# A change to a kernel

A Trainium2 kernel in Tile. Each change is traced through the code before it is run; then its result is given, and at the end why.

## The inputs

From the reference program:

~~~python
D_MODEL = 1024
BATCH = 1
SEQ = 1024
DEPTH = 1
DEC_BATCH = 8
DEC_SEQ = 8
PAST_LEN = 1024
PAGE_SIZE = 128
N_META = 16
ATTN_HEADS = 4
HEAD_DIM = 64
V_DIM = 2 * HEAD_DIM
ATTN_WIDTH = ATTN_HEADS * V_DIM
CONV_WIDTH = D_MODEL - ATTN_WIDTH
QK_COLS = ATTN_HEADS * 2 * HEAD_DIM
IN_COLS = 2 * QK_COLS + ATTN_WIDTH + 3 * CONV_WIDTH
CONV_K = 3
D_FF = 2816
Q_BLOCK = 128
RMS_EPS = 1e-6
SUBLN_EPS = 1e-5
NEG_INF = -1e30
kernel_name = "hymba_diffattn_shortconv_macaron_step"
_drawn_inputs = setup_inputs
def setup_inputs(seed: int = 0) -> dict:
    key = jax.random.key(seed)
    ks = jax.random.split(key, 32)
    n_pages = PAST_LEN // PAGE_SIZE
    n_used = DEC_BATCH * n_pages
    n_pool = n_used + n_used // 4
    f32 = jnp.float32
    def nrm(k, shape, scale):
        return jax.random.normal(k, shape, f32) * scale
    def gain(k):
        return 1.0 + nrm(k, (DEPTH, D_MODEL), 0.05)
    page_table = jax.random.permutation(ks[0], n_pool)[:n_used].reshape(DEC_BATCH, n_pages).astype(jnp.int32)
    return {
        "x_prompt": nrm(ks[1], (BATCH, SEQ, D_MODEL), 1.0),
        "x_sample": nrm(ks[2], (DEC_BATCH, DEC_SEQ, D_MODEL), 1.0),
        "cache_k": nrm(ks[3], (DEPTH, n_pool, PAGE_SIZE, ATTN_HEADS, 2, HEAD_DIM), 1.0),
        "cache_v": nrm(ks[4], (DEPTH, n_pool, PAGE_SIZE, ATTN_HEADS, V_DIM), 1.0),
        "state_conv": nrm(ks[5], (DEPTH, DEC_BATCH, CONV_K - 1, CONV_WIDTH), 1.0),
        "page_table": page_table,
        "meta_tokens": nrm(ks[6], (N_META, D_MODEL), 1.0),
        "ffn1_pre_g": gain(ks[7]),
        "ffn1_w_gate": nrm(ks[8], (DEPTH, D_MODEL, D_FF), D_MODEL ** -0.5),
        "ffn1_w_up": nrm(ks[9], (DEPTH, D_MODEL, D_FF), D_MODEL ** -0.5),
        "ffn1_w_down": nrm(ks[10], (DEPTH, D_FF, D_MODEL), D_FF ** -0.5),
        "ffn1_post_g": gain(ks[11]),
        "mix_pre_g": gain(ks[12]),
        "w_in": nrm(ks[13], (DEPTH, D_MODEL, IN_COLS), D_MODEL ** -0.5),
        "lambda_q1": nrm(ks[14], (DEPTH, HEAD_DIM), 0.1),
        "lambda_k1": nrm(ks[15], (DEPTH, HEAD_DIM), 0.1),
        "lambda_q2": nrm(ks[16], (DEPTH, HEAD_DIM), 0.1),
        "lambda_k2": nrm(ks[17], (DEPTH, HEAD_DIM), 0.1),
        "subln_g": 1.0 + nrm(ks[18], (DEPTH, V_DIM), 0.05),
        "conv_w": nrm(ks[19], (DEPTH, CONV_K, CONV_WIDTH), CONV_K ** -0.5),
        "w_out": nrm(ks[20], (DEPTH, D_MODEL, D_MODEL), D_MODEL ** -0.5),
        "mix_post_g": gain(ks[21]),
        "ffn2_pre_g": gain(ks[22]),
        "ffn2_w_gate": nrm(ks[23], (DEPTH, D_MODEL, D_FF), D_MODEL ** -0.5),
        "ffn2_w_up": nrm(ks[24], (DEPTH, D_MODEL, D_FF), D_MODEL ** -0.5),
        "ffn2_w_down": nrm(ks[25], (DEPTH, D_FF, D_MODEL), D_FF ** -0.5),
        "ffn2_post_g": gain(ks[26]),
    }
def setup_inputs(seed=0):
    import zlib
    import numpy as np
    out = dict(_drawn_inputs(seed))
    spreads = {}
    factors = {'lambda_q1': 8.0, 'subln_g': 2.692, 'ffn2_post_g': 3.556}
    for name, (base, spread) in spreads.items():
        noise = np.random.default_rng([zlib.crc32(name.encode()), seed]).standard_normal(out[name].shape)
        drawn = base * np.exp(spread * noise) if base else spread * noise
        out[name] = __import__('jax').numpy.asarray(drawn.astype(out[name].dtype))
    for name, factor in factors.items():
        out[name] = (out[name] * factor).astype(out[name].dtype)
    return out
~~~

## The kernel

This version passes the check below. Parts that the changes do not touch are left out, as marked.

~~~python
import math
from contextlib import ExitStack, contextmanager, nullcontext
import concourse.bass as bass
import concourse.tile as tile
from concourse import mybir
from concourse._compat import with_exitstack
F32 = mybir.dt.float32
F32R = mybir.dt.float32r
I32 = mybir.dt.int32
AF = mybir.ActivationFunctionType
ALU = mybir.AluOpType
AX = mybir.AxisListType
P = 128
D = 1024
C = D // P
N_META, SEQ = 16, 1024
TP = N_META + SEQ
DB, DT = 8, 8
TS = DB * DT
T = TP + TS
TG = [(0, 384), (384, 768), (768, 1104)]
H, DH, DV = 4, 64, 128
FF = 2816
NF = FF // P
BLOCKS = [2] * 11
PAGE, NPG = 128, 8
LAMBDA_INIT = 0.8 - 0.6 * math.exp(-0.0)
RMS_EPS, SUBLN_EPS = 1e-6, 1e-5
BW = 1104
K_ID, K_OND, K_ONV, K_MASK, K_MNEW, K_E, K_SEL, K_SGN = 0, 128, 256, 384, 896, 1536, 1568, 1600
K_W = 1602
@with_exitstack
def hybrid_step(ctx: ExitStack, tc: tile.TileContext, ins, outs, n_pool):
    nc = tc.nc
    pool = lambda name, bufs, space=None: ctx.enter_context(
        tc.tile_pool(name=name, bufs=bufs, **({"space": space} if space else {})))
    const = pool("const", 1)
    tmp = pool("tmp", 3)
    small = pool("small", 3)
    yp = pool("yp", 1)
    hs = pool("hs", 5)
    rawp = pool("raw", 2)
    dram = pool("dram", 1, bass.MemoryType.DRAM)
    def enter_pool(name, space=bass.MemoryType.SB):
        guard = tc.tile_pool(name=name, bufs=1, space=space, reuse_waits="tile")
        return guard, guard.__enter__()
    def enter_psum(name, **banks):
        guard, p = enter_pool(name, bass.MemoryType.PSUM)
        return guard, (p, banks)
    def leave(*guards):
        for g in guards:
            g.__exit__(None, None, None)
    MIX_BANKS = {"qk": 3, "fl": 2, "po": 2, "op": 1}
    MIX = {"qk": 9, "p": 6, "at": 5, "w": 4}
    FFN_BANKS = {"mm": 4, "dn": 3, "st": 1}
    ps_guard, psum = enter_psum("ps_in", **FFN_BANKS)
    act_guard, act = enter_pool("act_in")
    w_guard, wp = enter_pool("w_in")
    sync = nc.sync
    uid = [0]
    def nm(s):
        uid[0] += 1
        return f"{s}_{uid[0]}"
    def work(dt=F32):
        return hs.tile([P, BW], dt, tag="hs", name=nm("w"))
    def raw_tile(n=1024):
        return rawp.tile([P, BW], F32, tag="raw", name=nm("raw"))[:, :n]
    W_BUFS = [10]
    def w_tile():
        return wp.tile([P, 1024], F32R, tag="w", name=nm("w"), bufs=W_BUFS[0])
    def bank(tag):
        p, banks = psum
        return p.tile([P, 512], F32, tag=tag, name=nm(tag), bufs=banks[tag])
    cst = const.tile([P, K_W], F32, name="cst")
    sync.dma_start(cst, ins["consts"])
    ident = cst[:, K_ID:K_ID + P]
    onesD = cst[:, K_OND:K_OND + P]
    onesV = cst[:, K_ONV:K_ONV + P]
    gains = const.tile([P, 6, C], F32, name="gains")
    sync.dma_start(gains, ins["gains"])
    misc = const.tile([P, 13], F32, name="misc")
    sync.dma_start(misc, ins["misc"])
    lamv = tmp.tile([P, 4, DH], F32, tag="q", name="lamv", bufs=1)
    sync.dma_start(lamv, ins["lams"].to_broadcast([P, 4, DH]))
    pt = const.tile([1, DB * NPG], I32, name="pt")
# ... lines 86 to 89 left out
    one = const.tile([1, 1], F32, name="one")
    nc.vector.memset(one, 1.0)
    sub_g = const.tile([P, 1], F32, name="sub_g")
    nc.vector.tensor_scalar(sub_g, misc[:, 12:13], 1.0 - LAMBDA_INIT, None, op0=ALU.mult)
    eps_r = const.tile([P, 1], F32, name="eps_r")
    nc.vector.memset(eps_r, RMS_EPS)
    eps_s = const.tile([P, 1], F32, name="eps_s")
    nc.vector.memset(eps_s, SUBLN_EPS)
    lt = tmp.tile([P, 2, DH], F32, tag="r", name="lt", bufs=2)
    nc.vector.tensor_tensor(lt, lamv[:, 0::2, :], lamv[:, 1::2, :], op=ALU.mult)
    ls = const.tile([P, 2], F32, name="ls")
    nc.vector.tensor_reduce(ls, lt, op=ALU.add, axis=AX.X)
    nc.scalar.activation(ls, ls, AF.Exp)
    lr = const.tile([P, 2], F32, name="lr")
    nc.vector.memset(lr[:, 0:1], 1.0)
    nc.vector.scalar_tensor_tensor(lr[:, 1:2], ls[:, 1:2], -LAMBDA_INIT, ls[:, 0:1],
                                   op0=ALU.add, op1=ALU.subtract)
    sgn = const.tile([P, 1], F32, name="sgn")
    nc.vector.scalar_tensor_tensor(sgn, cst[:, K_SGN + 1:K_SGN + 2], lr[:, 1:2],
                                   cst[:, K_SGN:K_SGN + 1], op0=ALU.mult, op1=ALU.add)
    x_spill = [dram.tile([P, C, b - a], F32, name=f"x_spill{i}") for i, (a, b) in enumerate(TG)]
    x_mid = [dram.tile([P, C, b - a], F32, name=f"x_mid{i}") for i, (a, b) in enumerate(TG)]
    qk_spill = dram.tile([8, P, 2, TP], F32, name="qk_spill")
    v_spill = dram.tile([H, P, 2, 9, DV], F32, name="v_spill")
    part_spill = [dram.tile([P, C, b - a], F32, name=f"part_spill{i}") for i, (a, b) in enumerate(TG)]
    oc_spill = dram.tile([8, P, T], F32, name="oc_spill")
    def split_unit(src, low_on):
        hi, lo = w_tile(), w_tile()
        raw = raw_tile()
        sync.dma_start(raw, src)
        nc.scalar.activation(hi, raw, AF.Copy)
        low_on.tensor_tensor(lo, raw, hi.bitcast(F32), op=ALU.subtract)
        return hi, lo
    last_pe = [None]
    def three(ps, lh, ll, rh, rl, first, last):
        nc.tensor.matmul(ps, lh, rh, start=first, stop=False)
        nc.tensor.matmul(ps, lh, rl, start=False, stop=False)
        last_pe[0] = nc.tensor.matmul(ps, ll, rh, start=False, stop=last).ins
    def in_turn(f, *args):
        with tc.issue_after(last_pe[0]):
            return f(*args)
    TMP = {"q": 1, "r": 2, "sq": 2, "ss": 3, "xr": 4}
    def temp(tag, n):
        return tmp.tile([P, 384], F32, tag=tag, name=nm(tag), bufs=TMP[tag])[:, :n]
    def rsqrt(r, ss_ps, n, eps_t, eps, load=True, on=nc.vector):
        q = temp("q", n)
        if load:
            tc.keep_in_program_order(nc.scalar.preload_act_table_set("natural_log_exp_and_others"))
        nc.scalar.activation(q, ss_ps, AF.Ln, bias=eps_t)
        nc.scalar.activation(r, q, AF.Exp, scale=-0.5)
        nc.scalar.activation(q, r, AF.Square)
        nc.vector.scalar_tensor_tensor(q, ss_ps, eps, q, op0=ALU.add, op1=ALU.mult)
        on.tensor_scalar(q, q, -0.5, 1.5, op0=ALU.mult, op1=ALU.add)
        on.tensor_tensor(r, r, q, op=ALU.mult)
        return r
    def sq_add(ss, src, first, n, on):
        if first:
            nc.scalar.activation(ss, src, AF.Square)
        else:
            s = temp("sq", n)
            nc.scalar.activation(s, src, AF.Square)
            on.tensor_tensor(ss, ss, s, op=ALU.add)
    def mean_r(r, ss, n):
        ps = bank("st")[:, :n]
        nc.tensor.matmul(ps, onesD, ss, start=True, stop=True)
        return rsqrt(r, ps, n, eps_r, RMS_EPS)
    def norm_r(i, ss):
        n = TG[i][1] - TG[i][0]
        return mean_r(const.tile([P, n], F32, tag=f"R{i}", name=nm("R"), bufs=1), ss, n)
    def act_tiles(i):
        n = TG[i][1] - TG[i][0]
        return (act.tile([P, C, n], F32R, tag=f"ah{i}", name=nm("ah")),
                act.tile([P, C, n], F32R, tag=f"al{i}", name=nm("al")))
    def y_tile(i):
        return yp.tile([P, C, TG[i][1] - TG[i][0]], F32, tag=f"y{i}", name=nm("y"))
    def split_gain(ah, al, x, c, g):
        gc = gains[:, g, c:c + 1]
        nc.scalar.activation(ah[:, c, :], x, AF.Copy, scale=gc)
        nc.vector.scalar_tensor_tensor(al[:, c, :], x, gc, ah[:, c, :].bitcast(F32), op0=ALU.mult, op1=ALU.subtract)
    AD = [1, 1, 0, 1, 1, 0, 1, 0]
    SQ = [1,0]*4
    def junction(i, y, ss, res, g_post, g_pre, dst):
        n = TG[i][1] - TG[i][0]
        xr = act.tile([P, C, n], F32, tag=f"ah{i}", name=nm("xr"), bufs=1)
        sync.dma_start(xr, res)
        r = mean_r(temp("r", n), ss, n)
        if g_pre is not None:
            ss2 = temp("ss", n)
            ah, al = act_tiles(i)
        for c in range(C):
            x = y[:, c, :]
            nc.vector.scalar_tensor_tensor(x, x, gains[:, g_post, c:c + 1], r, op0=ALU.mult, op1=ALU.mult)
            (nc.gpsimd if g_pre is not None or AD[c] else nc.vector).tensor_tensor(x, x, xr[:, c, :], op=ALU.add)
            if g_pre is not None:
                split_gain(ah, al, x, c, g_pre)
                sq_add(ss2, x, c == 0, n, nc.gpsimd if SQ[c] else nc.vector)
            elif c % 2:
                sync.dma_start(dst[:, c - 1:c + 1, :], y[:, c - 1:c + 1, :])
        if g_pre is None:
            yield None
        else:
            sync.dma_start(dst, y)
            yield ah, al
            yield norm_r(i, ss2)
    class Inputs:
        def __init__(self):
            self.of = [None] * 3
        def __getitem__(self, i):
            return self.of[i]
        def halves(self, i, gen):
            self.of[i] = next(gen)
        def rms(self, i, gen):
            self.of[i] += (next(gen),)
    def products(i, ws):
        ps = [bank("mm")[:, :TG[i][1] - TG[i][0]] for _ in ws]
        for c in range(C):
            s = slice(c * P, (c + 1) * P)
            for p_, w in zip(ps, ws):
                three(p_, w[0][:, s], w[1][:, s], a[i][0][:, c, :], a[i][1][:, c, :], c == 0, c == C - 1)
        return ps
    def meet(gens, run, n, tail):
# ... lines 211 to 224 left out
        for u in range(n):
            in_turn(run, 2, [u])
    def ffn(gens, pre, tail, w_gu, w_dn, g_post, g_pre, res, dst, fetch):
        ys = [y_tile(i) for i in range(3)]
        f0 = 0
        for b, nb in enumerate(BLOCKS):
# ... lines 231 to 234 left out
            hid = {}
            def gate(i, f, pg):
                t0, t1 = TG[i]
                g = sg[f][:, t0:t1]
                nc.vector.tensor_tensor(g, pg, a[i][2], op=ALU.mult)
                nc.scalar.activation(g, g, AF.Silu)
                nc.gpsimd.tensor_tensor(g, g, a[i][2], op=ALU.mult)
            def half(i, f, x):
                if (f, i) in hid:
                    n = TG[i][1] - TG[i][0]
                    return hid[f, i][:, x * n:(x + 1) * n]
                return hid[f][x][:, TG[i][0]:TG[i][1]]
            def up(i, f, pu):
                v = sg[f][:, TG[i][0]:TG[i][1]]
                hh, hl = half(i, f, 0), half(i, f, 1)
                nc.vector.tensor_tensor(v, v, pu, op=ALU.mult)
                nc.scalar.activation(hh, v, AF.Copy)
                nc.vector.tensor_tensor(hl, v, hh.bitcast(F32), op=ALU.subtract)
            def down(i, d):
                t0, t1 = TG[i]
                ps = bank("dn")[:, :t1 - t0]
                s = slice(d * P, (d + 1) * P)
                for f in fs:
                    three(ps, wd[f][0][:, s], wd[f][1][:, s], half(i, f, 0), half(i, f, 1), f == fs[0], f == fs[-1])
                if b == 0:
                    nc.scalar.activation(ys[i][:, d, :], ps, AF.Copy)
                else:
                    nc.vector.tensor_tensor(ys[i][:, d, :], ys[i][:, d, :], ps, op=ALU.add)
            def w_down(f):
                wd[f] = split_unit(w_dn[f * P:(f + 1) * P, :], nc.vector)
            if not last:
                todo = [(f, x) for f in fs for x in range(2)]
                if b == 0:
# ... lines 268 to 270 left out
                    pre.append(split_unit(w_gu[1, 0], nc.gpsimd))
                    def run(i, us):
                        for u, ps in zip(us, products(i, [pre[u] for u in us])):
                            f, x = head[u]
                            (gate, up)[x](i, f, ps)
# ... lines 276 to 302 left out
            def ups(i, f):
                hid[f, i] = work(F32R)
                up(i, f, products(i, [gu[f]])[0])
            def downs(i):
                n = TG[i][1] - TG[i][0]
                ss = temp("ss", n)
                for d in range(C):
                    down(i, d)
                    sq_add(ss, ys[i][:, d, :], d == 0, n, (nc.vector, nc.gpsimd)[d % 2])
                gens.append(junction(i, ys[i], ss, res[i], g_post, g_pre, dst[i]))
            def ended(i):
                if fetch:
                    nxt.halves(i, gens[i])
                else:
                    next(gens[i])
# ... lines 318 to 338 left out
        ah, al = act_tiles(i)
# ... lines 340 to 353 left out
    w_in = ins["w_in"]
    extra = yp.tile([P, 2112], F32, tag="y2", name="extra")
    qs = extra[:, 0:1024].rearrange("p (h b q) -> p h b q", h=H, b=DB)
    ks = extra[:, 1024:1344].rearrange("p (h k) -> p h k", h=H)
    o_s = extra[:, 1344:1600].rearrange("p (h b q) -> p h b q", h=H, b=DB)
    v_new = extra[:80, 1600:2112]
    nc.gpsimd.memset(extra[:, 0:1024], 0.0)
    def proj(u):
        w = split_unit(w_in[u], nc.gpsimd)
        return lambda i: products(i, [w])[0]
    def prompt_part(i):
        return TG[i][0], min(TG[i][1], TP)
    def qk_part(i, x, ps):
        nc.vector.tensor_tensor(x[:, TG[i][0]:TG[i][1]], ps, a[i][2], op=ALU.mult)
    def store(u, x):
        h = u % 4
        if u < 8:
            hl = yp.tile([P, 2, TP], F32R, tag=f"y{u % 2}", name=nm("hl"))
# ... lines 372 to 381 left out
        else:
            sync.dma_start(outs["v_t"][h], x[:, :T])
            hl = yp.tile([P, 2, 9, DV], F32R, tag=f"y{u % 2}", name=nm("hl"))
            for j0, j1, n, rows in ((0, 4, P, P), (4, 8, P, P), (8, 9, 80, N_META)):
                ps = bank("dn")
                for j in range(j0, j1):
                    nc.tensor.transpose(ps[:n, (j - j0) * P:(j - j0 + 1) * P], x[:, j * P:j * P + n], ident)
                hi, lo = hl[:rows, 0, j0:j1, :], hl[:rows, 1, j0:j1, :]
                src = ps[:rows, :(j1 - j0) * P].rearrange("p (j e) -> p j e", j=j1 - j0)
                nc.scalar.activation(hi, src, AF.Copy)
                nc.vector.tensor_tensor(lo, src, hi.bitcast(F32), op=ALU.subtract)
            nc.scalar.activation(v_new[:, h * DV:(h + 1) * DV], ps[:80, :P], AF.Copy)
            sync.dma_start(v_spill[h, :, :, 0:8, :], hl[:, :, 0:8, :].bitcast(F32))
            sync.dma_start(v_spill[h, :N_META, :, 8, :], hl[:N_META, :, 8, :].bitcast(F32))
    def load_qk(h, new, got=(), n=6):
        got = list(got)
        for x in range(len(got), n):
            u, parts = ((h, (0, 1)), (4 + h, (0, 0)), (4 + h, (1, 1)))[x % 3]
            r = slice(x // 3 * DH, (x // 3 + 1) * DH)
            t = new()
            for half, part_ in enumerate(parts):
                sync.dma_start(t[half * DH:(half + 1) * DH, :].bitcast(F32), qk_spill[u, r, part_, :])
            got.append(t)
        return got
    def load_v(h):
        t = act.tile([P, 2, 9, DV], F32R, tag="vs", name=nm("vs"), bufs=2)
        sync.dma_start(t[:, :, 0:8, :].bitcast(F32), v_spill[h, :, :, 0:8, :])
        sync.dma_start(t[:N_META, :, 8, :].bitcast(F32), v_spill[h, :N_META, :, 8, :])
        return t[:, 0], t[:, 1]
    def conv_chunk(j):
        u = wp.tile([P, TP + 2], F32, tag="u", name=nm("u"), bufs=1)
        us = tmp.tile([P, DB, 10], F32, tag="us", name=nm("us"), bufs=1)
        nc.gpsimd.memset(u[:, 0:2], 0.0)
        sync.dma_start(us[:, :, 0:2], ins["state"][j])
        taps = [misc[:, j * 3 + t:j * 3 + t + 1] for t in range(3)]
        width = lambda i: TG[i][1] - TG[i][0]
        gate = [temp("xr", width(i)) for i in range(3)]
        for unit, x in ((16 + j, 0), (20 + j, 1)):
            get = proj(unit)
            for i in range(3):
                ps, g = get(i), gate[i]
                if x == 0:
                    nc.scalar.activation(g, ps, AF.Copy)
                    nc.gpsimd.tensor_tensor(g, g, a[i][2], op=ALU.mult)
                else:
                    nc.vector.tensor_tensor(g, g, ps, op=ALU.mult)
        get = proj(12 + j)
        for i in range(3):
            T0, T1 = TG[i]
            t0, t1 = prompt_part(i)
            n = t1 - t0
            R, g = a[i][2], gate[i]
            nc.gpsimd.tensor_tensor(u[:, 2 + t0:2 + t1], g[:, :n], R[:, :n], op=ALU.mult)
            y = temp("ss", T1 - T0)
            nc.vector.tensor_scalar(y[:, :n], u[:, t0:t1], taps[0], None, op0=ALU.mult)
            for t in (1, 2):
                nc.vector.scalar_tensor_tensor(y[:, :n], u[:, t0 + t:t1 + t], taps[t], y[:, :n], op0=ALU.mult, op1=ALU.add)
            if i == 2:
                v3 = lambda ap: ap.rearrange("p (b q) -> p b q", b=DB)
                nc.vector.tensor_tensor(us[:, :, 2:10], v3(g[:, n:n + TS]), v3(R[:, n:n + TS]), op=ALU.mult)
                yy = v3(y[:, n:n + TS])
                nc.vector.tensor_scalar(yy, us[:, :, 0:8], taps[0], None, op0=ALU.mult)
                for t in (1, 2):
                    nc.vector.scalar_tensor_tensor(yy, us[:, :, t:t + 8], taps[t], yy, op0=ALU.mult, op1=ALU.add)
            nc.gpsimd.tensor_tensor(y, y, R, op=ALU.mult)
            co = temp("xr", T1 - T0)
            nc.vector.tensor_tensor(co, y, get(i), op=ALU.mult)
            sync.dma_start(oc_spill[4 + j][:, T0:T1], co)
        sync.dma_start(outs["conv_p"][j], u[:, TP:TP + 2])
        sync.dma_start(outs["conv_s"][j], us[:, :, 8:10])
    def sub_norm(po, n, dst):
        sq = temp("sq", n)
        nc.scalar.activation(sq, po, AF.Square)
        ps = bank("po")[:, :n]
        nc.tensor.matmul(ps, onesV, sq, start=True, stop=True)
        r = rsqrt(temp("r", n), ps, n, eps_s, SUBLN_EPS, load=False, on=nc.gpsimd)
        o = temp("xr", n)
        nc.vector.scalar_tensor_tensor(o, po, sub_g, r, op0=ALU.mult, op1=ALU.mult)
        sync.dma_start(dst, o)
    def prompt_jobs(h, qk):
        pairs = {}
        def scores(qi):
            (q1, kh, kl), _ = [qk[h][0][x::3] for x in range(3)], None
            rows = N_META if qi == 0 else P
            q0 = 0 if qi == 0 else N_META + (qi - 1) * P
            nk = N_META + qi * P
            npc = -(-nk // 512)
            cuts = [(nk * x // npc) // 16 * 16 for x in range(npc)] + [nk]
            p = [act.tile([P, TP], F32, tag="p", name=nm("p"), bufs=MIX["p"]) for _ in range(2)]
            mx = small.tile([P, 2, 4], F32, tag="mx", name=nm("mx"), bufs=4)
            for m in range(2):
                for x in range(npc):
                    k0, k1 = cuts[x], cuts[x + 1]
                    ps = bank("qk")[:rows, :k1 - k0]
                    lt = q1[m][:, q0:q0 + rows]
                    nc.tensor.matmul(ps, lt, kh[m][:, k0:k1], start=True, stop=False)
                    last_pe[0] = nc.tensor.matmul(ps, lt, kl[m][:, k0:k1], start=False, stop=True).ins
                    if x == npc - 1:
                        if qi == 0:
                            mk = cst[:rows, K_MASK + 384:K_MASK + 384 + rows]
                        else:
                            mk = cst[:rows, K_MASK + 512 - (k1 - k0):K_MASK + 512]
                    else:
                        mk = cst[:rows, K_MASK:K_MASK + 1].to_broadcast([rows, k1 - k0])
                    nc.vector.tensor_tensor_reduce(p[m][:rows, k0:k1], ps, mk, scale=DH ** -0.5, scalar=-3e38,
                                                   op0=ALU.add, op1=ALU.max, accum_out=mx[:rows, m, x:x + 1])
            return rows, nk, npc, p, mx
        def weights(got):
            rows, nk, npc, p, mx = got
            nm_ = small.tile([P, 2], F32, tag="nm", name=nm("nm"))
            nc.vector.tensor_reduce(nm_[:rows], mx[:rows, :, :npc], op=ALU.max, axis=AX.X, negate=True)
            sm = small.tile([P, 2], F32, tag="sm", name=nm("sm"))
            for m in (1, 0):
                nc.scalar.activation(p[m][:rows, :nk], p[m][:rows, :nk], AF.Exp, bias=nm_[:rows, m:m + 1],
                                     accum_out=sm[:rows, m:m + 1])
            nc.vector.reciprocal(sm[:rows], sm[:rows])
            nc.vector.tensor_tensor(sm[:rows], sm[:rows], lr[:rows], op=ALU.mult)
            nc.gpsimd.tensor_scalar(p[1][:rows, :nk], p[1][:rows, :nk], sm[:rows, 1:2], 1.0, op0=ALU.mult, op1=ALU.mult)
            nc.vector.scalar_tensor_tensor(p[0][:rows, :nk], p[0][:rows, :nk], sm[:rows, 0:1], p[1][:rows, :nk],
                                           op0=ALU.mult, op1=ALU.add)
            return p[0]
        def halves(pr):
            qa, qb = 2 * pr + 1, 2 * pr + 2
            lead = N_META if pr == 0 else 0
            new = lambda: act.tile([P, 1088], F32R, tag="at", name=nm("at"), bufs=MIX["at"])
# ... lines 507 to 518 left out
        def flip(aw, qi):
            pr = max(qi - 1, 0) // 2
            rows = N_META if qi == 0 else P
            if qi == 0 or (qi % 2 and pr):
                halves(pr)
            tiles = pairs[pr]
            off = 0 if qi == 0 else (N_META if pr == 0 else 0) + (qi - 1) % 2 * P
            def out(ps, j0, n, kr):
                for j in range(j0, j0 + n, 2):
                    m = min(2, j0 + n - j)
                    src = ps[:kr, (j - j0) * P:(j - j0 + m) * P].rearrange("p (j q) -> p j q", q=P)[:, :, :rows]
                    t = tiles[j // 2]
                    dh, dl = t[:kr, 0:m, off:off + rows], t[:kr, 2:2 + m, off:off + rows]
                    nc.scalar.activation(dh, src, AF.Copy)
                    nc.vector.tensor_tensor(dl, src, dh.bitcast(F32), op=ALU.subtract)
            for j0 in range(0, qi, 4):
                js = range(j0, min(j0 + 4, qi))
                ps = bank("fl")
                for j in js:
                    nc.tensor.transpose(ps[:, (j - j0) * P:(j - j0) * P + rows], aw[:rows, j * P:(j + 1) * P],
                                        ident[:rows, :rows])
                out(ps, j0, len(js), P)
            ps = bank("fl")
            nc.tensor.transpose(ps[:N_META, :rows], aw[:rows, qi * P:qi * P + N_META], ident[:rows, :rows])
            t = tiles[qi // 2]
            dh, dl = t[:N_META, qi % 2, off:off + rows], t[:N_META, 2 + qi % 2, off:off + rows]
            nc.scalar.activation(dh, ps[:N_META, :rows], AF.Copy)
            nc.vector.tensor_tensor(dl, ps[:N_META, :rows], dh.bitcast(F32), op=ALU.subtract)
            if qi and qi % 2 == 0:
                w = 272 if pr == 0 else 256
                po = bank("po")[:, :w]
                for j in range(qi + 1):
                    t, jj = tiles[j // 2], j % 2
                    kr = N_META if j == qi else P
                    vh, vl = qk[h][1]
                    three(po, vh[:kr, j, :], vl[:kr, j, :], t[:kr, jj, :w], t[:kr, 2 + jj, :w],
                          j == 0, j == qi)
                c0 = 0 if pr == 0 else N_META + pr * 256
                sub_norm(po, w, oc_spill[h][:, c0:c0 + w])
        return [(lambda _, qi=qi: scores(qi), weights, lambda aw, qi=qi: flip(aw, qi)) for qi in range(9)]
    places, paged = {}, []
    def page(pg, cache, tag):
        if tag not in places:
            t = yp.tile([P, 6, 512], F32, tag={"kp": "y0", "vp": "y1"}[tag], name=nm(tag))
            places[tag] = [t[:, n, :] for n in range(6)] + [None] * 3
        t = places[tag].pop(0)
        places[tag].append(t)
        if t is None:
            t = wp.tile([P, 512], F32, tag=tag, name=nm(tag), bufs=3)
        paged.append(sync.dma_start(t, cache[bass.ds(pg, 1)].rearrange("o p f -> (o p) f")).ins)
        return t
    def sample_jobs(b):
        vt_ = []
        def scores(_):
            p = wp.tile([P, BW], F32, tag="p", name=nm("p"), bufs=2)
            with tc.issue_after(paged[-2 * NPG - 1]) if b > 1 else nullcontext():
                pgs = [sync.value_load(pt[0:1, b * NPG + g:b * NPG + g + 1], min_val=0, max_val=n_pool - 1)
                       for g in range(NPG)]
            kt = [page(pg, ins["cache_k"], "kp") for pg in pgs]
            mx = small.tile([P, 2, 4], F32, tag="mx", name=nm("mx"), bufs=4)
            for x in range(3):
                ps = bank("sa")
                n = 512 if x < 2 else 80
                if x < 2:
                    for g in range(4):
                        for h in range(H):
                            nc.tensor.matmul(ps[32 * h:32 * h + 32, g * P:(g + 1) * P], qs[:, h, b, :],
                                             kt[4 * x + g][:, h * P:(h + 1) * P],
                                             start=True, stop=True, tile_position=(0, 32 * h))
                    mk = cst[:, K_MASK:K_MASK + 1].to_broadcast([P, n])
                else:
                    for h in range(H):
                        nc.tensor.matmul(ps[32 * h:32 * h + 32, :80], qs[:, h, b, :], ks[:, h, :],
                                         start=True, stop=True, tile_position=(0, 32 * h))
                    mk = cst[:, K_MNEW + b * 80:K_MNEW + b * 80 + 80]
                nc.vector.tensor_tensor_reduce(p[:, 512 * x:512 * x + n], ps[:, :n], mk, scale=DH ** -0.5, scalar=-3e38,
                                               op0=ALU.add, op1=ALU.max, accum_out=mx[:, 0, x:x + 1])
            vt_.extend(page(pg, ins["cache_v"], "vp") for pg in pgs)
            return p, mx
        def weights(got):
            p, mx = got
            nm_ = small.tile([P, 2], F32, tag="nm", name=nm("nm"))
            nc.vector.tensor_reduce(nm_[:, 0:1], mx[:, 0, :3], op=ALU.max, axis=AX.X, negate=True)
            sm = small.tile([P, 2], F32, tag="sm", name=nm("sm"))
            nc.scalar.activation(p[:, :1104], p[:, :1104], AF.Exp, bias=nm_[:, 0:1], accum_out=sm[:, 0:1])
            nc.vector.reciprocal(sm[:, 0:1], sm[:, 0:1])
            nc.vector.tensor_tensor(sm[:, 0:1], sm[:, 0:1], sgn, op=ALU.mult)
            comb = small.tile([P, 32], F32, tag="comb", name=nm("comb"), bufs=2)
            nc.vector.tensor_scalar(comb, cst[:, K_E:K_E + 32], sm[:, 0:1], None, op0=ALU.mult)
            ps = bank("sa")
            for j in range(9):
                kr = P if j < 8 else 80
                nc.tensor.matmul(ps[:kr, 32 * j:32 * j + 32], p[:, P * j:P * j + kr], comb, start=True, stop=True)
            at = wp.tile([P, 9, 32], F32, tag="sat", name=nm("sat"), bufs=1)
            nc.vector.tensor_copy(at[:, 0:8, :], ps[:, 0:256].rearrange("p (j q) -> p j q", q=32))
            nc.vector.tensor_copy(at[:80, 8, :], ps[:80, 256:288])
            return at
        def values(at):
            pv = bank("sa")
            for r in range(2):
                for g in range(4):
                    j = 4 * r + g
                    nc.tensor.matmul(pv[32 * g:32 * g + 32, :], at[:, j, :], vt_[j],
                                     start=(r == 0), stop=(r == 1 and g > 0), tile_position=(0, 32 * g))
            nc.tensor.matmul(pv[0:32, :], at[:80, 8, :], v_new, start=False, stop=True, tile_position=(0, 0))
            ob = wp.tile([P, 512], F32, tag="ob", name=nm("ob"), bufs=1)
            nc.scalar.activation(ob, pv, AF.Copy)
            return ob
        def gather(ob):
            ps = bank("sa")
            for h in range(H):
                nc.tensor.matmul(ps[:, h * 8:h * 8 + 8], ob[:, h * DV:(h + 1) * DV], cst[:, K_SEL + 8 * h:K_SEL + 8 * h + 8],
                                 start=True, stop=True)
            nc.vector.tensor_copy(o_s[:, :, b, :], ps[:, :32].rearrange("p (h q) -> p h q", h=H))
            if b == DB - 1:
                sub_norm(o_s.rearrange("p h b q -> p (h b q)"), 256,
                         oc_spill[0:4, :, TP:T].rearrange("h p t -> p h t"))
        return [scores, weights, values, gather]
    xq = [work() for _ in range(4)]
    pre += [split_unit(w_in[u], nc.gpsimd) for u in (2, 3)]
    def run(i, us):
        for u, ps in zip(us, products(i, [pre[u] for u in us])):
            qk_part(i, xq[u], ps)
    meet(gens, run, 4, tail)
    for u in range(12):
        if u >= 4:
            xq.append(work())
            get = proj(u)
            for i in range(3):
                qk_part(i, xq[u], get(i))
        store(u, xq[u])
    leave(w_guard, ps_guard)
    ps_guard, psum = enter_psum("ps_conv", mm=4, sa=2, po=2)
    w_guard, wp = enter_pool("w_conv")
    W_BUFS[0] = 4
    tc.keep_in_program_order(nc.scalar.preload_act_table_set("natural_log_exp_and_others"))
    running, todo = [], [sample_jobs(b) for b in range(DB)]
    def advance(running, new):
        nxt = []
        for job, got in running + [(j, None) for j in new]:
            got = job[0](got)
            if job[1:]:
                nxt.append((job[1:], got))
        return nxt
    ahead = load_qk(0, lambda: work(F32R)[:, :TP], n=5)
    for j in range(4):
        for _ in range(2):
            running = advance(running, [todo.pop(0)])
            running = advance(running, [])
        conv_chunk(j)
    while running:
        running = advance(running, [])
    leave(w_guard, act_guard, ps_guard)
    ps_guard, psum = enter_psum("ps_mix", **MIX_BANKS)
    act_guard, act = enter_pool("mix")
    w_guard, wp = enter_pool("w_mix")
    new_qk = lambda: act.tile([P, TP], F32R, tag="qk", name=nm("qk"), bufs=MIX["qk"])
    w_out = ins["w_out"]
    mc = [yp.tile([P, C, b - a_], F32R, tag=f"y{i}", name=nm("mc")) for i, (a_, b) in enumerate(TG)]
    wc, loaded = {}, [None]
    def split_mix(m, raw, chunk, lo_on):
        for i, (t0, t1) in enumerate(TG):
            hi, lo = m[i][:, chunk, :], m[i][:, 4 + chunk, :]
            nc.scalar.activation(hi, raw[:, t0:t1], AF.Copy)
            lo_on.tensor_tensor(lo, raw[:, t0:t1], hi.bitcast(F32), op=ALU.subtract)
    def half_products(ps, w, m):
        for k in range(4):
            s = slice(k * P, (k + 1) * P)
            three(ps, w[0][:, s], w[1][:, s], m[:, k, :], m[:, 4 + k, :], k == 0, k == 3)
    def conv_part(d, i):
        if not wc:
            for k in range(4):
                raw = raw_tile(T)
                sync.dma_start(raw, oc_spill[4 + k])
                split_mix(mc, raw, k, (nc.gpsimd, nc.vector)[k % 2])
        if d not in wc:
            hi, lo = [wp.tile([P, 512], F32R, tag="w", name=nm("w"), bufs=MIX["w"]) for _ in range(2)]
            raw = raw_tile(512)
            loaded[0] = sync.dma_start(raw, w_out[1, d // 2, :, d % 2 * 512:d % 2 * 512 + 512]).ins
            nc.scalar.activation(hi, raw, AF.Copy)
            nc.gpsimd.tensor_tensor(lo, raw, hi.bitcast(F32), op=ALU.subtract)
            wc[d] = hi, lo
        n = TG[i][1] - TG[i][0]
        ps = bank("op")[:, :n]
        half_products(ps, wc[d], mc[i])
        t = temp("ss", n)
        nc.scalar.activation(t, ps, AF.Copy)
        sync.dma_start(part_spill[i][:, d, :], t)
    todo = [(d, i) for d in range(C) for i in range(3)]
    qk = {0: (load_qk(0, new_qk, ahead), load_v(0))}
    jobs = [job for h in range(H) for job in prompt_jobs(h, qk)]
    for step, job in enumerate(jobs):
        if step % 9 == 4 and step // 9 + 1 < H:
            with tc.issue_after(loaded[0]):
                qk[step // 9 + 1] = load_qk(step // 9 + 1, new_qk), load_v(step // 9 + 1)
        running = advance(running, [job])
        while len(todo) * len(jobs) > 24 * (len(jobs) - step - 1):
            in_turn(conv_part, *todo.pop(0))
    while running:
        running = advance(running, [])
    leave(w_guard, act_guard, ps_guard)
    ps_guard, psum = enter_psum("ps_out", **FFN_BANKS)
    w_guard, wp = enter_pool("w_out")
    act_guard, act = enter_pool("act_out")
    W_BUFS[0] = 10
    wo = [split_unit(w_out[0, x], nc.gpsimd) for x in range(4)]
    ma = [act.tile([P, C, b - a_], F32R, tag=f"al{i}", name=nm("ma"), bufs=1) for i, (a_, b) in enumerate(TG)]
    ys = [y_tile(i) for i in range(3)]
    for y, part_ in zip(ys, part_spill):
        sync.dma_start(y, part_)
    for i, (t0, t1) in enumerate(TG):
        raw = act.tile([P, C, t1 - t0], F32, tag=f"ah{i}", name=nm("raw"), bufs=1)
# ... lines 731 to 738 left out
    def out_proj(i):
        n = TG[i][1] - TG[i][0]
        for ds in (range(0, 4), range(4, 8)):
# ... lines 742 to 746 left out
            for d, p_ in zip(ds, ps):
                y = ys[i][:, d, :]
                nc.vector.tensor_tensor(y, y, p_, op=ALU.add)
                sq_add(ss[i], y, d == 0, n, (nc.vector, nc.gpsimd)[d % 2])
        gens.append(junction(i, ys[i], ss[i], x_spill[i], G_MPOST, G_F2PRE, x_mid[i]))
    out_proj(0)
    in_turn(out_proj, 1)
    a.halves(0, gens[0])
    a.rms(0, gens[0])
    a.halves(1, gens[1])
    pre.append(split_unit(ins["w2_gu"][0, 1], nc.gpsimd))
    ffn(gens, pre, lambda: out_proj(2), ins["w2_gu"], ins["w2_dn"], G_F2POST, None, x_mid, [outs[f"y{i}"] for i in range(3)], None)
    leave(act_guard, w_guard, ps_guard)
def _launch(arrays, n_pool):
    import concourse.bacc as bacc
    nc = bacc.Bacc("TRN2", target_bir_lowering=False, num_devices=1)
    ins = {k: nc.dram_tensor(f"in_{k}", v.shape, mybir.dt.from_np(v.dtype), kind="ExternalInput").ap()
           for k, v in arrays.items()}
    shapes = {"k_t": (H, P, T), "v_t": (H, P, T), "conv_p": (4, P, 2), "conv_s": (4, P, DB, 2)}
    shapes |= {f"y{i}": (P, C, b - a) for i, (a, b) in enumerate(TG)}
    outs = {k: nc.dram_tensor(f"out_{k}", s, F32, kind="ExternalOutput").ap() for k, s in shapes.items()}
    with tile.TileContext(nc, schedule_with_timeline_sim=True) as tc:
        hybrid_step(tc, ins, outs, n_pool)
    return nc
def _lay_out(np, i):
    f = np.float32
    g = lambda a: np.ascontiguousarray(a)
    x = np.concatenate([i["meta_tokens"], i["x_prompt"][0], i["x_sample"].reshape(TS, D)], 0)
    xt = x.T.reshape(C, P, T).transpose(1, 0, 2)
    a = {f"x{n}": g(xt[:, :, t0:t1]) for n, (t0, t1) in enumerate(TG)}
    cols = lambda w: w.reshape(C, P, -1, P).transpose(2, 1, 0, 3).reshape(-1, P, 1024)
    for n, s in (("w1", "ffn1"), ("w2", "ffn2")):
        a[f"{n}_gu"] = g(np.stack([cols(i[f"{s}_w_gate"][0]), cols(i[f"{s}_w_up"][0])], 1))
        a[f"{n}_dn"] = g(i[f"{s}_w_down"][0])
    w = i["w_in"][0]
    a["w_in"] = g(cols(w))
    a["w_out"] = g(cols(i["w_out"][0]).reshape(4, 2, P, 2, 512).transpose(3, 0, 2, 1, 4).reshape(2, 4, P, 1024))
    a["gains"] = g(np.stack([i[k][0].reshape(C, P).T for k in
                             ("ffn1_pre_g", "ffn1_post_g", "mix_pre_g", "mix_post_g", "ffn2_pre_g", "ffn2_post_g")], 1))
    a["misc"] = g(np.concatenate([i["conv_w"][0].reshape(3, 4, P).transpose(2, 1, 0).reshape(P, 12),
                                  i["subln_g"][0].reshape(P, 1)], 1))
    a["lams"] = g(np.stack([i[f"lambda_{k}"][0] for k in ("q1", "k1", "q2", "k2")])[None])
    a["page_table"] = g(i["page_table"].reshape(1, DB * NPG))
    n_pool = i["cache_k"].shape[1]
    a["cache_k"] = g(i["cache_k"][0].reshape(n_pool, PAGE, H, P).transpose(0, 3, 2, 1).reshape(n_pool, P, 512))
    a["cache_v"] = g(i["cache_v"][0].reshape(n_pool, PAGE, 512))
    a["state"] = g(i["state_conv"][0].reshape(DB, 2, 4, P).transpose(2, 3, 0, 1))
    c = np.zeros((P, K_W), f)
    r = np.arange(P)
    c[:, K_ID:K_ID + P] = np.eye(P)
    c[:, K_OND:K_OND + P] = 1.0 / D
    c[:, K_ONV:K_ONV + P] = 1.0 / DV
    neg = f(-8e30)
    c[:, K_MASK + 384:K_MASK + 512] = np.where(r[None, :] <= r[:, None], 0, neg)
    q = r % 8
    for b in range(DB):
        t = np.arange(80) - 16
        ok = (t[None, :] // 8 == b) & (t[None, :] >= 0) & (t[None, :] % 8 <= q[:, None])
        c[:, K_MNEW + b * 80:K_MNEW + b * 80 + 80] = np.where(ok, 0, neg)
    used = r % 32 < 16
    hq = (r // 32) * 8 + q
    c[:, K_E:K_E + 32] = (hq[:, None] == np.arange(32)[None, :]) & used[:, None]
    for h in range(H):
        c[:, K_SEL + 8 * h:K_SEL + 8 * h + 8] = (r[:, None] % 32 == 8 * h + np.arange(8)[None, :])
    c[:, K_SGN] = r % 32 < 8
    c[:, K_SGN + 1] = (r % 32 >= 8) & used
    a["consts"] = c
    return a, n_pool
# ... lines 815 to 817 left out
    arrays, n_pool = _lay_out(np, {k: np.asarray(v) for k, v in inputs.items()})
# ... lines 819 to 822 left out
    kt = g("k_t").transpose(2, 0, 1).reshape(T, H, 2, DH)
# ... lines 824 to 831 left out
~~~

## The check

Each version is built for the chip and then run in the instruction-level simulator with its race detector on. The run must end, and the outputs must be finite and agree with the reference within bounds. A version can fail by a data race, a semaphore race, a deadlock, NaN or inf, wrong values, a read of memory that it has not written, or a refusal by the build. The simulator fills memory that was never written with NaN and refuses most reads of bytes that still belong to an earlier tile. Tile gives a tile its slot at its first write; tiles of one tag take their slots in the order in which the code first writes them, while other ready work may be reordered; a deadlock over slots is found when the kernel is built.

## Change 1, to the kernel above

~~~diff
--- before.py
+++ after.py
@@ -57,6 +57,10 @@
     act_guard, act = enter_pool("act_in")
     w_guard, wp = enter_pool("w_in")
     sync = nc.sync
+    in_order = [False]
+    def dma(dst, src):
+        ins_ = sync.dma_start(dst, src)
+        return tc.keep_in_program_order(ins_) if in_order[0] else ins_
     uid = [0]
     def nm(s):
         uid[0] += 1
@@ -116,7 +120,7 @@
     def split_unit(src, low_on):
         hi, lo = w_tile(), w_tile()
         raw = raw_tile()
-        sync.dma_start(raw, src)
+        dma(raw, src)
         nc.scalar.activation(hi, raw, AF.Copy)
         low_on.tensor_tensor(lo, raw, hi.bitcast(F32), op=ALU.subtract)
         return hi, lo
@@ -167,11 +171,17 @@
         nc.scalar.activation(ah[:, c, :], x, AF.Copy, scale=gc)
         nc.vector.scalar_tensor_tensor(al[:, c, :], x, gc, ah[:, c, :].bitcast(F32), op0=ALU.mult, op1=ALU.subtract)
     AD = [1, 1, 0, 1, 1, 0, 1, 0]
-    SQ = [1,0]*4
+    SQ = [1, 1, 0, 0, 0, 0, 0, 0]
     def junction(i, y, ss, res, g_post, g_pre, dst):
         n = TG[i][1] - TG[i][0]
-        xr = act.tile([P, C, n], F32, tag=f"ah{i}", name=nm("xr"), bufs=1)
-        sync.dma_start(xr, res)
+        if g_pre is None:
+            xr = act.tile([P, C, n], F32, tag=f"ah{i}", name=nm("xr"), bufs=1)
+            sync.dma_start(xr, res)
+            xs = [xr[:, c, :] for c in range(C)]
+        else:
+            xs = [temp("xr", n) for _ in range(C)]
+            for c in range(C):
+                sync.dma_start(xs[c], res[:, c, :])
         r = mean_r(temp("r", n), ss, n)
         if g_pre is not None:
             ss2 = temp("ss", n)
@@ -179,7 +189,7 @@
         for c in range(C):
             x = y[:, c, :]
             nc.vector.scalar_tensor_tensor(x, x, gains[:, g_post, c:c + 1], r, op0=ALU.mult, op1=ALU.mult)
-            (nc.gpsimd if g_pre is not None or AD[c] else nc.vector).tensor_tensor(x, x, xr[:, c, :], op=ALU.add)
+            (nc.gpsimd if g_pre is not None or AD[c] else nc.vector).tensor_tensor(x, x, xs[c], op=ALU.add)
             if g_pre is not None:
                 split_gain(ah, al, x, c, g_pre)
                 sq_add(ss2, x, c == 0, n, nc.gpsimd if SQ[c] else nc.vector)
@@ -400,7 +410,7 @@
             r = slice(x // 3 * DH, (x // 3 + 1) * DH)
             t = new()
             for half, part_ in enumerate(parts):
-                sync.dma_start(t[half * DH:(half + 1) * DH, :].bitcast(F32), qk_spill[u, r, part_, :])
+                dma(t[half * DH:(half + 1) * DH, :].bitcast(F32), qk_spill[u, r, part_, :])
             got.append(t)
         return got
     def load_v(h):
@@ -408,16 +418,23 @@
         sync.dma_start(t[:, :, 0:8, :].bitcast(F32), v_spill[h, :, :, 0:8, :])
         sync.dma_start(t[:N_META, :, 8, :].bitcast(F32), v_spill[h, :N_META, :, 8, :])
         return t[:, 0], t[:, 1]
+    later, ahead = [], []
+    conv_units = [x + j for j in range(4) for x in (16, 20, 12)]
+    def conv_unit():
+        if conv_units:
+            ahead.append(split_unit(w_in[conv_units.pop(0)], nc.gpsimd))
+        w = ahead.pop(0)
+        return lambda i: in_turn(products, i, [w])[0]
     def conv_chunk(j):
         u = wp.tile([P, TP + 2], F32, tag="u", name=nm("u"), bufs=1)
         us = tmp.tile([P, DB, 10], F32, tag="us", name=nm("us"), bufs=1)
         nc.gpsimd.memset(u[:, 0:2], 0.0)
-        sync.dma_start(us[:, :, 0:2], ins["state"][j])
+        dma(us[:, :, 0:2], ins["state"][j])
         taps = [misc[:, j * 3 + t:j * 3 + t + 1] for t in range(3)]
         width = lambda i: TG[i][1] - TG[i][0]
         gate = [temp("xr", width(i)) for i in range(3)]
-        for unit, x in ((16 + j, 0), (20 + j, 1)):
-            get = proj(unit)
+        for x in range(2):
+            get = conv_unit()
             for i in range(3):
                 ps, g = get(i), gate[i]
                 if x == 0:
@@ -425,7 +442,8 @@
                     nc.gpsimd.tensor_tensor(g, g, a[i][2], op=ALU.mult)
                 else:
                     nc.vector.tensor_tensor(g, g, ps, op=ALU.mult)
-        get = proj(12 + j)
+                yield
+        get = conv_unit()
         for i in range(3):
             T0, T1 = TG[i]
             t0, t1 = prompt_part(i)
@@ -446,9 +464,11 @@
             nc.gpsimd.tensor_tensor(y, y, R, op=ALU.mult)
             co = temp("xr", T1 - T0)
             nc.vector.tensor_tensor(co, y, get(i), op=ALU.mult)
-            sync.dma_start(oc_spill[4 + j][:, T0:T1], co)
-        sync.dma_start(outs["conv_p"][j], u[:, TP:TP + 2])
-        sync.dma_start(outs["conv_s"][j], us[:, :, 8:10])
+            later.append(lambda co=co, T0=T0, T1=T1: dma(oc_spill[4 + j][:, T0:T1], co))
+            if i < 2:
+                yield
+        later.append(lambda: (dma(outs["conv_p"][j], u[:, TP:TP + 2]), dma(outs["conv_s"][j], us[:, :, 8:10])))
+        yield
     def sub_norm(po, n, dst):
         sq = temp("sq", n)
         nc.scalar.activation(sq, po, AF.Square)
@@ -565,16 +585,19 @@
         places[tag].append(t)
         if t is None:
             t = wp.tile([P, 512], F32, tag=tag, name=nm(tag), bufs=3)
-        paged.append(sync.dma_start(t, cache[bass.ds(pg, 1)].rearrange("o p f -> (o p) f")).ins)
+        paged.append(dma(t, cache[bass.ds(pg, 1)].rearrange("o p f -> (o p) f")).ins)
         return t
     def sample_jobs(b):
-        vt_ = []
+        def load_k():
+            with tc.issue_after(paged[-2 * NPG - 1]) if b > 1 else nullcontext():
+                pages[b] = [sync.value_load(pt[0:1, b * NPG + g:b * NPG + g + 1], min_val=0, max_val=n_pool - 1)
+                            for g in range(NPG)]
+            kt.extend(page(pg, ins["cache_k"], "kp") for pg in pages[b])
+        def load_v():
+            vt.extend(page(pg, ins["cache_v"], "vp") for pg in pages[b])
+        kt, vt, pages = [], [], {}
         def scores(_):
             p = wp.tile([P, BW], F32, tag="p", name=nm("p"), bufs=2)
-            with tc.issue_after(paged[-2 * NPG - 1]) if b > 1 else nullcontext():
-                pgs = [sync.value_load(pt[0:1, b * NPG + g:b * NPG + g + 1], min_val=0, max_val=n_pool - 1)
-                       for g in range(NPG)]
-            kt = [page(pg, ins["cache_k"], "kp") for pg in pgs]
             mx = small.tile([P, 2, 4], F32, tag="mx", name=nm("mx"), bufs=4)
             for x in range(3):
                 ps = bank("sa")
@@ -588,12 +611,11 @@
                     mk = cst[:, K_MASK:K_MASK + 1].to_broadcast([P, n])
                 else:
                     for h in range(H):
-                        nc.tensor.matmul(ps[32 * h:32 * h + 32, :80], qs[:, h, b, :], ks[:, h, :],
-                                         start=True, stop=True, tile_position=(0, 32 * h))
+                        last_pe[0] = nc.tensor.matmul(ps[32 * h:32 * h + 32, :80], qs[:, h, b, :], ks[:, h, :],
+                                                      start=True, stop=True, tile_position=(0, 32 * h)).ins
                     mk = cst[:, K_MNEW + b * 80:K_MNEW + b * 80 + 80]
                 nc.vector.tensor_tensor_reduce(p[:, 512 * x:512 * x + n], ps[:, :n], mk, scale=DH ** -0.5, scalar=-3e38,
                                                op0=ALU.add, op1=ALU.max, accum_out=mx[:, 0, x:x + 1])
-            vt_.extend(page(pg, ins["cache_v"], "vp") for pg in pgs)
             return p, mx
         def weights(got):
             p, mx = got
@@ -608,7 +630,8 @@
             ps = bank("sa")
             for j in range(9):
                 kr = P if j < 8 else 80
-                nc.tensor.matmul(ps[:kr, 32 * j:32 * j + 32], p[:, P * j:P * j + kr], comb, start=True, stop=True)
+                last_pe[0] = nc.tensor.matmul(ps[:kr, 32 * j:32 * j + 32], p[:, P * j:P * j + kr], comb,
+                                              start=True, stop=True).ins
             at = wp.tile([P, 9, 32], F32, tag="sat", name=nm("sat"), bufs=1)
             nc.vector.tensor_copy(at[:, 0:8, :], ps[:, 0:256].rearrange("p (j q) -> p j q", q=32))
             nc.vector.tensor_copy(at[:80, 8, :], ps[:80, 256:288])
@@ -618,22 +641,23 @@
             for r in range(2):
                 for g in range(4):
                     j = 4 * r + g
-                    nc.tensor.matmul(pv[32 * g:32 * g + 32, :], at[:, j, :], vt_[j],
+                    nc.tensor.matmul(pv[32 * g:32 * g + 32, :], at[:, j, :], vt[j],
                                      start=(r == 0), stop=(r == 1 and g > 0), tile_position=(0, 32 * g))
-            nc.tensor.matmul(pv[0:32, :], at[:80, 8, :], v_new, start=False, stop=True, tile_position=(0, 0))
+            last_pe[0] = nc.tensor.matmul(pv[0:32, :], at[:80, 8, :], v_new, start=False, stop=True,
+                                          tile_position=(0, 0)).ins
             ob = wp.tile([P, 512], F32, tag="ob", name=nm("ob"), bufs=1)
             nc.scalar.activation(ob, pv, AF.Copy)
             return ob
         def gather(ob):
             ps = bank("sa")
             for h in range(H):
-                nc.tensor.matmul(ps[:, h * 8:h * 8 + 8], ob[:, h * DV:(h + 1) * DV], cst[:, K_SEL + 8 * h:K_SEL + 8 * h + 8],
-                                 start=True, stop=True)
+                last_pe[0] = nc.tensor.matmul(ps[:, h * 8:h * 8 + 8], ob[:, h * DV:(h + 1) * DV],
+                                              cst[:, K_SEL + 8 * h:K_SEL + 8 * h + 8], start=True, stop=True).ins
             nc.vector.tensor_copy(o_s[:, :, b, :], ps[:, :32].rearrange("p (h q) -> p h q", h=H))
             if b == DB - 1:
                 sub_norm(o_s.rearrange("p h b q -> p (h b q)"), 256,
                          oc_spill[0:4, :, TP:T].rearrange("h p t -> p h t"))
-        return [scores, weights, values, gather]
+        return [scores, weights, values, gather], load_k, load_v
     xq = [work() for _ in range(4)]
     pre += [split_unit(w_in[u], nc.gpsimd) for u in (2, 3)]
     def run(i, us):
@@ -652,7 +676,6 @@
     w_guard, wp = enter_pool("w_conv")
     W_BUFS[0] = 4
     tc.keep_in_program_order(nc.scalar.preload_act_table_set("natural_log_exp_and_others"))
-    running, todo = [], [sample_jobs(b) for b in range(DB)]
     def advance(running, new):
         nxt = []
         for job, got in running + [(j, None) for j in new]:
@@ -660,14 +683,32 @@
             if job[1:]:
                 nxt.append((job[1:], got))
         return nxt
-    ahead = load_qk(0, lambda: work(F32R)[:, :TP], n=5)
-    for j in range(4):
-        for _ in range(2):
-            running = advance(running, [todo.pop(0)])
-            running = advance(running, [])
-        conv_chunk(j)
-    while running:
-        running = advance(running, [])
+    in_order[0] = True
+    ahead.append(split_unit(w_in[conv_units.pop(0)], nc.gpsimd))
+    samples = [sample_jobs(b) for b in range(DB)]
+    samples[0][1]()
+    samples[0][2]()
+    state, qk0, due = {}, [], []
+    def stage(b, x):
+        state[b] = in_turn(samples[b][0][x], state.get(b))
+        if x in (0, 2) and b + 1 < DB:
+            later.append(samples[b + 1][1 + x // 2])
+    turns = [(0, 0), None]
+    for b in range(DB):
+        turns += [(b + 1, 0)] * (b < DB - 1) + [(b, x) for x in (1, 2, 3)]
+    for n, _ in enumerate(g for j in range(4) for g in conv_chunk(j)):
+        for f in due:
+            f()
+        due, later[:] = later[:], []
+        if n and turns:
+            turn = turns.pop(0)
+            if turn:
+                stage(*turn)
+        if 24 <= n < 29:
+            qk0 = load_qk(0, lambda: work(F32R)[:, :TP], qk0, n - 23)
+    for f in due + later:
+        f()
+    in_order[0] = False
     leave(w_guard, act_guard, ps_guard)
     ps_guard, psum = enter_psum("ps_mix", **MIX_BANKS)
     act_guard, act = enter_pool("mix")
@@ -705,7 +746,8 @@
         nc.scalar.activation(t, ps, AF.Copy)
         sync.dma_start(part_spill[i][:, d, :], t)
     todo = [(d, i) for d in range(C) for i in range(3)]
-    qk = {0: (load_qk(0, new_qk, ahead), load_v(0))}
+    qk = {0: (load_qk(0, new_qk, qk0), load_v(0))}
+    running = []
     jobs = [job for h in range(H) for job in prompt_jobs(h, qk)]
     for step, job in enumerate(jobs):
         if step % 9 == 4 and step // 9 + 1 < H:
@@ -765,7 +807,7 @@
     shapes = {"k_t": (H, P, T), "v_t": (H, P, T), "conv_p": (4, P, 2), "conv_s": (4, P, DB, 2)}
     shapes |= {f"y{i}": (P, C, b - a) for i, (a, b) in enumerate(TG)}
     outs = {k: nc.dram_tensor(f"out_{k}", s, F32, kind="ExternalOutput").ap() for k, s in shapes.items()}
-    with tile.TileContext(nc, schedule_with_timeline_sim=True) as tc:
+    with tile.TileContext(nc) as tc:
         hybrid_step(tc, ins, outs, n_pool)
     return nc
 def _lay_out(np, i):
~~~

### Trace

1. The diff in order.
 - `dma()`: a sync-queue DMA, marked `keep_in_program_order` while `in_order[0]` is true.
 - `split_unit`: its load goes through `dma`.
 - `SQ`: the engine choice for square sums changes.
 - `junction`: with `g_pre` set, eight `xr` temps (4 slots) replace the `ah{i}` residual tile.
 - `load_qk`: uses `dma`.
 - `conv_unit`: prefetches one weight unit through `ahead` (tag `w`, 4 slots).
 - `conv_chunk`: becomes a generator. Its stores of `co`, `u` and `us` go to `later`, and the load of `us` uses `dma`.
 - `page` uses `dma`. `sample_jobs` returns stages plus `load_k` and `load_v`.
 - Sample matmuls set `last_pe[0]`.
 - Driver: one loop over generator trips with `due`, `later` and `turns`; `qk0` is loaded at trips 24 to 28.
 - `TileContext` loses its timeline option.

2. Junction. Can eight tiles on 4 `xr` slots block? `sync.dma_start(xs[c], res[:, c, :])` is issued for c = 0..7 before any use. Loads 0 to 3 take slots. Load 4 needs `xs[0]` released, after the gpsimd add at c = 0. That add needs `r`, which comes from `ss` through the `st` bank and not from any later load. These DMAs are unmarked (`in_order[0]` is False, or plain `sync`), so other ready work may pass them. Each `xs[c]` is written whole over `n` columns by its own DMA before `tensor_tensor(x, x, xs[c], op=ALU.add)`. Closed by that line. For `SQ`, c = 0 goes to the `first` branch on ScalarE, and the rest are SBUF adds legal on either engine.

3. Weight prefetch. Can the `w` ring block? Before the loop, `ahead` receives unit 16 (2 of 4 slots). At trip 0 `conv_unit` loads unit 20 (the other 2) and pops 16. At trip 3 it loads unit 12 into the slots of 16, whose three `products` were traced in trips 0 to 2. At trip 6 unit 17 replaces 20, used in trips 3 to 5. Every freeing read is traced before the write that needs it. At the end `conv_units` is empty and `ahead.pop(0)` still yields the last unit. The order 16, 20, 12 matches gate, gate, multiply. No fault.

4. Sample pages. `stage(0, 0)` puts `load_k` of sample 1 on `later`, and `stage(0, 2)` puts `load_v` of sample 1 there. `load_k` fills `pages[b]` before `load_v` reads it. At b = 2, `paged` holds 32 entries, so `paged[-17]` is index 15, the last V page of sample 0; it exists. `turns` has 2 + 7·4 + 3 = 33 entries for trips 1 to 35, so all stages run.

5. Deferred `co` stores. The `xr` ring of chunk 0 is gate0, gate1, gate2, co0 in slots 0 to 3, then co1 in slot 0 and co2 in slot 1. Gate0 is last read at i = 0, before co1; gate1 at i = 1, before co2. The next chunk's gates take slots 2, 3, 0. Slot 3 (co0) is stored in trip 7 and slot 0 (co1) in trip 8, both before trip 9. The lambda binds `co`, `T0` and `T1`; `j` belongs to its own generator frame. This ring is sound.

6. Deferred `u` and `us` stores, both tags `bufs=1`. Does the store of chunk j come before the first write of chunk j + 1's tiles? Trips per chunk: three yields for x = 0, three for x = 1, two in the last loop (`if i < 2`), one at the end: 9, so chunk 0 uses n = 0..8.
 - Trip 8: the generator runs i = 2, appends the co2 store and then `later.append(lambda: (dma(outs["conv_p"][j], ...), dma(outs["conv_s"][j], us[:, :, 8:10])))`, and yields. The loop runs the old `due`, then `due, later[:] = later[:], []` moves the new entries to `due`. They are not issued yet.
 - Trip 9: the `for` first advances the generator. Chunk 0 ends and `conv_chunk(1)` starts: new `u` and `us` tiles, `nc.gpsimd.memset(u[:, 0:2], 0.0)`, then `dma(us[:, :, 0:2], ins["state"][j])`, then the weight load and products, then a yield. Only now does `for f in due: f()` issue the chunk 0 stores.

7. Consequence of that order. The new `us` takes its slot at its first write, the state load. The only slot of tag `us` is held by chunk 0's tile until all its accessors finish, and the `conv_s` store, which reads `us[:, :, 8:10]` of chunk 0, is one of them. So the state load waits for that store.

8. Could the scheduler lift the store ahead of the load? Both go through `dma` with `in_order[0] = True` (set before the loop, cleared after), so both carry `keep_in_program_order` on the same sync queue. The load was traced first, so, where only marked transfers are traced between the two, the store must follow it. Then the load waits for the store's release and the store waits for the load: a cycle. The `memset` of the new `u` also waits, on the `conv_p` store, which then sits behind the same load. Unmarked work may be reordered, but none of it frees the `us` slot. The earlier code issued both stores inside `conv_chunk(j)` before chunk j + 1 began, unmarked; the move to `later` removed that order.

9. Is anything before trip 9 sure to fail? At chunk 0, `us` and `u` have no earlier holder. Remaining places: `qk0` grows from 1 to 5 tiles in `hs` (5 slots) at n = 24..28, after all `xq` stores are traced; `running = []` is re-created before the mix loop. Parts of `store` and `halves` are left out, but they do not bear on the cycle.

10. Weighing. The cycle over the single `us` slot does not depend on timing: it follows from the trace order at a chunk's start and the marks, where only marked transfers are traced between the load and the stores. The forecast is that the build finds a deadlock at the start of conv chunk 1. The remaining doubt is the exact strength of `keep_in_program_order`, which its name and use here support.

Verdict before the run: it deadlocks (chance of passing: 5 in 100).

### Result

The version deadlocked.

~~~text
DeadlockException: Deadlock detected!
Tile u_1055_9607 (needed by I-9609, InstMemset from kernel.py::431) is waiting for a slot of tag 'u' of pool 'w_conv' (bufs=1); all of that tag's slots are held by u_984_8867.
Tile us_1056_9608 (needed by I-9610, InstDMACopy from kernel.py::62) is waiting for a slot of tag 'us' of pool 'tmp' (bufs=1); all of that tag's slots are held by us_985_8868.
If the tiles on a line above must be live at the same time, raise bufs= for their tag or give some of them another tag.
  line 861, in kernel: nc = _launch(arrays, n_pool)
  line 810, in _launch: with tile.TileContext(nc) as tc:
~~~

## Trying a fix

I-9609 (the `memset` needing `u_1055_9607`) and I-9610 (the state load for `us_1056_9608`) await `u_984_8867` and `us_985_8868`, whose marked stores follow I-9610. The stores must be traced before their chunk's last yield.

~~~diff
--- before.py
+++ after.py
@@ -468,5 +468,6 @@
             if i < 2:
                 yield
-        later.append(lambda: (dma(outs["conv_p"][j], u[:, TP:TP + 2]), dma(outs["conv_s"][j], us[:, :, 8:10])))
+        dma(outs["conv_p"][j], u[:, TP:TP + 2])
+        dma(outs["conv_s"][j], us[:, :, 8:10])
         yield
     def sub_norm(po, n, dst):
~~~

Both stores are now traced in trip 8, before chunk 1's `memset` and state load in trip 9, and need only work traced earlier. No slot or byte is added. The `w`, `xr`, `kp` and `vp` reuses also free before they write. What remains is a later fault that the deadlock hid: up to 24 page numbers may be live in registers, and the phases after the conv chunks have not yet been reached. A pass is likely. Chance of passing: 83 in 100.

The patched version passed the check.

The run confirms that tracing both stores before the last yield removes the deadlock; the patched version was not run on a chip. The patch cures the fault for the check and gives up only the deferral of these two stores. The `co` stores stay deferred. The cause's "must be traced before their chunk's last yield" is too strong: a place after that yield but before the next `memset` also orders them. `bufs=2` on both tags should break the cycle as well, because a chunk would then not need the slots of the chunk just before it; it is untested and costs space.

## Why change 1 failed

The rule, from the code and the message: a marked store that frees a one-slot tag must be traced before a marked load on the same queue that reuses the slot, where only marked transfers are traced between the two.

The earlier passing kernel issued both stores unmarked inside `conv_chunk(j)`, before the next chunk's first writes.

On a chip. The build stops while the instructions are being ordered, so no program exists and nothing reaches a chip.

The trace in hindsight. The message confirms that both first writes wait for their slots.

Step 4 is false at "`paged` holds 32 entries, so `paged[-17]` is index 15, the last V page of sample 0". `load_k` of sample 2 is queued at trip 3 and runs at trip 5, while `load_v` of sample 1 runs at trip 7. At trip 5 `paged` holds 24 entries, so `paged[-17]` is index 7, the last K page of sample 0. The entry still exists, so the conclusion there holds.

Step 9's claim about `hs` leans on `store`, partly left out. The deadlock and the pass after reordering the traced stores bear out step 10's reading of `keep_in_program_order` only for trip 18, where all transfers traced between the load and the stores are marked.

To carry over. When stores are deferred to a later loop trip and their queue is held to program order, check, for every tag that has no free slot, that the deferred store is issued before any marked transfer that must wait for the slot. Count the trips, including whether the generator advances before the deferred list runs.
